# A change to a kernel

A Trainium2 kernel in raw Bass. Each change is traced through the code before it is run; then its result is given, and at the end why.

## The inputs

From the reference program:

~~~python
D_MODEL = 1024
BATCH = 1
SEQ = 256
DEPTH = 2
F32 = jnp.float32
N_EVEN = (DEPTH + 1) // 2
N_ODD = DEPTH // 2
EPS = 1e-6
ROPE_THETA = 500000.0
HG_DIM = 128
HG_WIDTH = D_MODEL // 2
HG_HEADS = HG_WIDTH // HG_DIM
HG_CHUNK = 64
NSA_HD = 64
NSA_WIDTH = D_MODEL // 2
NSA_HEADS = NSA_WIDTH // NSA_HD
NSA_KV = 2
CMP_LEN = 32
CMP_STRIDE = 16
CMP_HIDDEN = 256
SEL_LEN = 64
SEL_TOPN = 8
NSA_WINDOW = 512
NSA_QBLOCK = 64
FORCE_BONUS = 1e4
SWA_HD = 64
SWA_HEADS = D_MODEL // SWA_HD
SWA_KV = 2
SWA_WINDOW = 128
SWA_QBLOCK = 128
N_GROUPS = 4
EXP_PER_GROUP = 8
N_EXPERTS = N_GROUPS * EXP_PER_GROUP
TOP_K = 2
EXPERT_FF = 512
MOE_BLOCK = 256
EV_PROJ = 4 * HG_WIDTH + NSA_WIDTH + 6 * NSA_KV * NSA_HD + 3 * NSA_HEADS
OD_PROJ = SWA_HEADS * SWA_HD + 2 * SWA_KV * SWA_HD
kernel_name = 'hybrid_hgrn2_nsa_swa_hmoe'
~~~

The reference program's inputs, by name, type and shape:

~~~text
x: float32 [1, 256, 1024]
ev_norm: float32 [1, 1024]
ev_w_in: float32 [1, 1024, 3352]
hg_lb_logits: float32 [2, 512]
hg_out_gain: float32 [1, 128]
nsa_q_gain: float32 [1, 64]
nsa_k_gain: float32 [1, 3, 64]
nsa_cmp_pe: float32 [1, 2, 32, 64]
nsa_cmp_w1: float32 [1, 2, 2048, 256]
nsa_cmp_w2: float32 [1, 2, 256, 64]
ev_w_out: float32 [1, 1024, 1024]
od_norm: float32 [1, 1024]
od_w_in: float32 [1, 1024, 1280]
swa_q_gain: float32 [1, 64]
swa_k_gain: float32 [1, 64]
swa_sinks: float32 [1, 16]
od_w_out: float32 [1, 1024, 1024]
moe_norm: float32 [2, 1024]
moe_w_grp: float32 [2, 1024, 4]
moe_b_grp: float32 [2, 4]
moe_w_exp: float32 [2, 1024, 32]
moe_b_exp: float32 [2, 32]
moe_w_gate: float32 [2, 32, 1024, 512]
moe_w_up: float32 [2, 32, 1024, 512]
moe_w_down: float32 [2, 32, 512, 1024]
~~~

## The kernel

This version passes the check below. Parts that the changes do not touch are left out, as marked.

~~~python
from contextlib import ExitStack
import numpy as np
import concourse.bass as bass
from concourse import mybir
P = 128
S = 256
TT = S // P
D = 1024
KD = D // P
EPS = 1e-6
HG_H, HG_D = 4, 128
HGW = HG_H * HG_D
HD = 64
NH, NG = 8, 2
CMP_LEN, CMP_STRIDE, CMP_HID = 32, 16, 256
NCMP = S // CMP_STRIDE - CMP_LEN // CMP_STRIDE + 1
SW_H, SW_G = 16, 2
N_EXP, N_GRP, FF = 32, 4, 512
NR = N_GRP + N_EXP
CAP = 32
QE = 4
# ... lines 22 to 45 stand in the diff
        out[name] = (at, at + n)
        at += n
    return out, at
SMALL, SMALL_N = columns([
    ("g0", KD), ("g1", KD), ("g2", KD), ("g3", KD), ("lb", 2 * HG_H), ("hgg", HG_D),
    ("qg", HD), ("kcg", HD), ("ksg", HD), ("kwg", HD), ("sqg", HD), ("skg", HD),
    ("pe", 2 * CMP_LEN // 2), ("sink", SW_H), ("rb0", NR), ("rb1", NR),
    ("rw0", KD * NR), ("rw1", KD * NR), ("w2", 2 * 2 * HD)])
# ... lines 54 to 56 left out
    ("cadd", TT * 16), ("cmul", TT * 16), ("cos", TT * 8), ("sin", TT * 8), ("ccos", 8), ("csin", 8),
    ("iota", CAP), ("rev", N_EXP), ("bd", 4), ("sum", 64), ("fold", 32), ("thr", MAXP - 1)])
def build(nc, weights, small, table, x_in, out):
    F, I32 = mybir.dt.float32, mybir.dt.int32
    ALU, ACT, AX = mybir.AluOpType, mybir.ActivationFunctionType, mybir.AxisListType
    ctx = ExitStack()
    with ctx:
        def sb(name, shape, dt=F):
# ... lines 65 to 77 stand in the diff
        blocks = side[0][:, 3072:4096].rearrange("p (k l g n) -> p k l g n", k=2, l=CMP_LEN // 2, g=2)
        qT = side[1][:, 0:2048].rearrange("p (a t) -> p a t", a=SW_H // 2)
        kT_lo = side[1][:, 2048:3072].rearrange("p (k t) -> p k t", k=4)
        kT_hi = side[1][:, 3072:4096].rearrange("p (k t) -> p k t", k=4)
        hT = side[2][:, 0:2048].rearrange("p (k t) -> p k t", k=KD)
        prob = side[2][:, 2048:4096].rearrange("p (b c) -> p b c", b=2)
        at = 0
        def piece(shape, names, **sizes):
            nonlocal at
            n = int(np.prod(shape))
            at += n
            return side[3][:, at - n:at].rearrange("p (%s) -> p %s" % (names, names), **sizes)
# ... lines 90 to 95 left out
        assert at <= CW
        scr = sb("scr", [P, TT * 12 * HD])
        gate = sb("gate", [P, TT, NH, 3])
        st = sb("st", [P, 312])
        rank = sb("rank", [P, TT, N_EXP])
        wexp = sb("wexp", [P, TT, N_EXP])
        loop_end = sb("loop_end", [1, 2], I32)
        loop_f = sb("loop_f", [P, 2])
# ... lines 104 to 124 left out
        flat = heads[:, :, :, :].rearrange("p a h d -> p (a h d)")
        kcd = flat[0:16, 768:1024].rearrange("p (g r d) -> p g r d", g=2, r=2)
        pc = flat[:, 1024:1280].rearrange("p (a h n) -> p a h n", a=TT, h=NH)
        rt = flat[:, 1280:1280 + 5 * TT * N_EXP].rearrange("p (r a e) -> p r a e", r=5, a=TT)
        lg = flat[:, 1280 + 5 * TT * N_EXP:1280 + 5 * TT * N_EXP + TT * NR].rearrange("p (a n) -> p a n", a=TT)
        gatherT = probT[:, 0, :].rearrange("p (k c) -> p k c", k=KD)
        yq = probT[:, 1, :]
        scr6 = scr[:, :].rearrange("p (b a c) -> p b a c", b=6, a=2)
# ... lines 133 to 138 stand in the diff
            return TB[0:parts, TABLE[name][0]:TABLE[name][1]]
        ident = tb("id")
        ST, _ = columns([("ssq", 2), ("var", 2), ("rs", 2), ("nt", 8), ("eps", 1), ("lbm", 4), ("lbe", 8),
                         ("lbs", 4), ("lb", 4),
                         ("omlb", 4), ("hs", 32), ("hr", 32), ("nm", 16), ("rmax", 16), ("es", 32), ("rc", 16),
                         ("cm", 16), ("cd", 16), ("gs", 8), ("gr", 8), ("sink8", 16), ("gm", 2),
                         ("ge", 8), ("gsum", 2), ("m1", 2), ("m2", 2), ("w1", 2), ("w2", 2),
                         ("e2", 2), ("gk", 8), ("km", 2), ("cmx", 1), ("over", 8), ("np", 1), ("rcp", 2)])
        def s(name, parts=P):
            return st[0:parts, ST[name][0]:ST[name][1]]
# ... lines 149 to 155 stand in the diff
        x_ready, ssq_ready, rs_ready, xn_ready = sem("x_ready"), sem("ssq_ready"), sem("rs_ready"), sem("xn_ready")
        rs_refined = sem("rs_refined")
        hT_turned, hT_halves = sem("hT_turned"), [sem("hT_first_half"), sem("hT_second_half")]
        lb_sub, lb_exp, lb_ready = sem("lb_sub"), sem("lb_exp"), sem("lb_ready")
        hq_ready, gates_read = sem("hq_ready"), sem("gates_read")
        gate_parts_ready, gates_done = sem("gate_parts_ready"), sem("gates_done")
        raw_done, heads_projected = sem("raw_done"), sem("heads_projected")
        hv_done, hgate_done = sem("hv_done"), sem("hgate_done")
# ... lines 164 to 177 left out
        scored, masked, shifted, exped = sem("scored"), sem("masked"), sem("shifted"), sem("exped")
        prob_turned, probT_ready, pv_done, o_done = (sem("prob_turned"), sem("probT_ready"), sem("pv_done"),
                                                     sem("o_done"))
        hg_o, hg_sq, hg_ssq, hg_rs, cat_ready = (sem("hg_o"), sem("hg_sq"), sem("hg_ssq"), sem("hg_rs"),
                                                 sem("cat_ready"))
        cat_turned, catT_ready, out_done = sem("cat_turned"), sem("catT_ready"), sem("out_done")
        routed, grp_shift, grp_exp, e2_shift, e2_exp = (sem("routed"), sem("grp_shift"), sem("grp_exp"),
                                                        sem("e2_shift"), sem("e2_exp"))
        chosen, ranked, route_ready = sem("chosen"), sem("ranked"), sem("route_ready")
        m_pick, m_pickw_turned, m_pickT = sem("m_pick"), sem("m_pickw_turned"), sem("m_pickT")
# ... lines 188 to 195 left out
        units = even_units + odd_units
        U1 = len(even_units)
# ... lines 198 to 204 left out
        def key_slot(u, h):
            layer, b = units[u][0:2]
            return 2 * b + h // 4 if layer == 0 else h // 8
        def width(u):
            return P if units[u][2] == 0 else S
        def scores_at(u, j):
            w = width(u)
            return PS[:, j * w // 512, j * w % 512:j * w % 512 + w]
        def out_bank(u, j):
            return 4 + j // 4 if units[u][2] == 0 else 4 + u % 2
        block = ctx.enter_context(nc.Block())
        @block.sync
# ... lines 217 to 246 stand in the diff
            sp.wait_ge(stored, 16 * TT)
        @block.gpsimd
        def _(pool):
            pool.memset(s("eps"), EPS).then_inc(zeroed, 1)
            pool.wait_ge(zeroed, 1)
            pool.memset(scT[:, :, :, :], 0.0).then_inc(zeroed, 1)
            pool.wait_ge(zeroed, 2)
            pool.memset(lrest, 0.0).then_inc(zeroed, 1)
# ... lines 255 to 279 left out
                n += 1
                pool.wait_ge(pool_step, n)
                pool.tensor_tensor(a[:, :, 1, :], a[:, :, 1, :], a[:, :, 0, m - 1:m].broadcast_to([P, nb, m]),
                                   ALU.add).then_inc(sums_ready, 1)
                pool.wait_ge(sums_ready, lv)
            for t in range(TT):
                pool.wait_ge(hgate_ready, t + 1)
                pool.tensor_tensor(hgate[:, t, :].rearrange("p (h d) -> p h d", h=HG_H),
# ... lines 288 to 294 stand in the diff
            pool.wait_ge(zeroed, 13)
# ... lines 296 to 305 stand in the diff
                        pe.wait_ge(ident_loaded, 16)
                    pe.wait_ge(xn_ready, t + 1)
                elif u == 2:
                    pe.wait_ge(m_acc[t], iters * 2)
                else:
                    pe.wait_ge(x_ready, 2 * TT * (u // 2) + 2 * t + half + 1)
                source = x if u else xn
                for k in range(4 * half, 4 * half + 4):
                    tr = pe.transpose(PS[:, 2 * t + half, (k % 4) * P:(k % 4 + 1) * P],
                                      source[:, t, k * P:(k + 1) * P], ident)
                tr.then_inc(hT_turned, 1)
            def hT_complete(u, t, half):
                pe.wait_ge(hT_halves[half], TT * u + t + 1)
            def project(w, bank, t, n, ks=range(KD)):
                for k in ks:
                    mm = pe.matmul(PS[:, bank, 0:n], hT[:, k, t * P:(t + 1) * P], w[:, k, 0:n],
                                   start=(k == 0), stop=(k == KD - 1))
                return mm
            def project_T(w, bank0):
                for h in range(HG_H):
                    for k in range(KD):
                        mm = pe.matmul(PS[:, bank0 + h // 2, (h % 2) * S:(h % 2 + 1) * S],
                                       w[:, k, h * P:(h + 1) * P], hT[:, k, :],
                                       start=(k == 0), stop=(k == KD - 1))
                return mm
            def cols(w):
                return w.rearrange("p (k n) -> p k n", k=KD)
# ... lines 333 to 352 left out
            def scores(u):
                if u >= 1:
                    pe.wait_ge(masked, u)
                _, _, t, h0, n = units[u]
# ... lines 357 to 361 left out
                mm.then_inc(scored, 1)
# ... lines 363 to 370 left out
            def values(u):
                _, _, t, h0, n = units[u]
                pe.wait_ge(probT_ready, u + 1)
                before = u - 1 if units[u][2] == 1 and u >= 1 and units[u - 1][2] == 1 else u
# ... lines 375 to 401 left out
                if layer == 1:
                    pe.wait_ge(zeroed, 14)
            def turn_cat(layer, t):
                pe.wait_ge(cat_ready, TT * layer + t + 1)
                b = 0 if t else 6
                for k in range(KD):
                    tr = pe.transpose(PS[:, b + k // 4, (k % 4) * P:(k % 4 + 1) * P],
# ... lines 409 to 415 stand in the diff
                if KD - 1 in ks:
                    mm.then_inc(chunk_done if t else out_done, 1)
            def heads_of(w, q, n):
                return project(w, groups[q][4], groups[q][0], n)
            for t in range(TT):
                for half in range(2):
                    turn_tokens(0, t, half)
# ... lines 423 to 425 left out
            project_T(cols(landed(0)), 4).then_inc(chunk_done, 1)
            project_T(cols(landed(1)), 6).then_inc(chunk_done, 1)
            w = cols(landed(2))
            heads_of(w, 0, 512).then_inc(heads_projected, 1)
            level(0)
            heads_of(w, 1, 512).then_inc(chunk_done, 1)
            level(1)
            w = cols(landed(3))
            pe.wait_ge(logf_ready, 1)
            for c in range(4):
                for k in range(KD):
                    for half in range(2):
                        mm = pe.matmul(PS[half * HD:(half + 1) * HD, 4, c * P:(c + 1) * P],
                                       w[:, k, c * HD:(c + 1) * HD], hT[:, k, half:S:2],
                                       start=(k == 0), stop=(k == KD - 1))
            mm.then_inc(raw_done, 1)
            for k in range(KD):
                j = k % 4
                mm = pe.matmul(PS[32 * j:32 * j + 32, 5, 0:S], w[:, k, 4 * HD:4 * HD + 32], hT[:, k, :],
                               start=(k < 4), stop=(k >= KD - 4))
            mm.then_inc(chunk_done, 1)
# ... lines 447 to 452 left out
            w = cols(landed(4))
            heads_of(w, 2, 512).then_inc(heads_projected, 1)
            level(3)
            heads_of(w, 3, 512).then_inc(chunk_done, 1)
            level(4)
            w1 = [landed(5 + kv).rearrange("p (l n) -> p l n", l=CMP_LEN // 2) for kv in range(2)]
# ... lines 459 to 461 left out
            for l in range(half):
                for kv in range(2):
# ... lines 464 to 468 left out
                    if l == half - 1:
                        mm.then_inc(chunk_done, 1)
# ... lines 471 to 476 left out
            w_values = cols(landed(7))
# ... lines 478 to 495 left out
            project(w_values, 4, 1, 512).then_inc(chunk_done, 1)
# ... lines 497 to 512 left out
            w = cols(landed(8))
# ... lines 514 to 517 left out
            project(w, 7, 1, 512).then_inc(chunk_done, 1)
# ... lines 519 to 555 left out
            out_projection(0, 0, 0, 9, None)
# ... lines 557 to 559 left out
            out_projection(0, 0, 1, 9, None, range(KD // 2))
            turn_cat(0, 1)
            out_projection(0, 0, 1, 9, None, range(KD // 2, KD))
            def router(layer, c, iters):
                out_projection(layer, 1, 0, c, iters)
                u = 2 * layer + 1
                turn_tokens(u, 0, 0)
                turn_tokens(u, 0, 1)
                out_projection(layer, 1, 1, c, iters, range(KD // 2))
                turn_tokens(u, 1, 0)
                out_projection(layer, 1, 1, c, iters, range(KD // 2, KD))
                rw = sm("rw%d" % layer).rearrange("p (k n) -> p k n", k=KD)
                for t in range(TT):
                    for half in range(2):
                        if (t, half) == (1, 1):
                            turn_tokens(u, 1, 1)
                        hT_complete(u, t, half)
                        for k in range(4 * half, 4 * half + 4):
                            mm = pe.matmul(PS[:, 6, t * 64:t * 64 + NR], hT[:, k, t * P:(t + 1) * P], rw[:, k, :],
                                           start=(k == 0), stop=(k == KD - 1))
                mm.then_inc(routed, 1)
                pe.wait_ge(chosen, layer + 1)
                m = rt[:, 0, :, :]
                pe.matmul(PS[:, 7, 0:32], tb("tri"), m[:, 0, :], start=True, stop=True)
                pe.matmul(PS[:, 7, 32:64], tb("tri"), m[:, 1, :], start=True, stop=False)
# ... lines 585 to 596 stand in the diff
                        for t in range(TT):
                            d = 4 * half + k
                            mm = pe.matmul(PS[:, half, k * P:(k + 1) * P], xn[:, t, d * P:(d + 1) * P],
                                           pick[:, t, :], start=(t == 0), stop=(t == TT - 1))
                    mm.then_inc(m_gathered, 1)
                    if half == 0:
                        pe.wait_ge(m_pick, i + 1 + layer)
                        for t in range(TT):
                            tr = pe.transpose(PS[:, 2, t * P:(t + 1) * P], pickw[:, t, :], ident)
                        tr.then_inc(m_pickw_turned, 1)
                pe.wait_ge(m_pickT, i + 1)
                for e in range(QE):
# ... lines 609 to 616 stand in the diff
                            for f in range(4):
# ... lines 618 to 635 stand in the diff
                    if n >= 2:
# ... lines 637 to 665 stand in the diff
            pe.wait_ge(head_sq, G1 + 1)
            heads_of(wq0, G1 + 4, 512).then_inc(chunk_done, 1)
            pe.wait_ge(q_read, 3)
            keys_read(1)
            scores(U1)
            turn_queries(G1 + 3, 2)
            pe.wait_ge(head_sq, G1 + 2)
            heads_of(wq1, G1 + 5, 512).then_inc(chunk_done, 1)
# ... lines 674 to 683 left out
            scores(U1 + 3)
            turn_probs(U1 + 2)
            pe.wait_ge(q_read, 6)
            scores(U1 + 4)
            values(U1 + 2)
            turn_cat(1, 0)
            turn_probs(U1 + 3)
# ... lines 691 to 705 stand in the diff
            def link(ins):
                steps[0] += 1
                ins.then_inc(act_step, 1)
                act.wait_ge(act_step, steps[0])
            def banks(b, n):
                return PS[:, b:b + n, :].rearrange("p b c -> p (b c)")
# ... lines 712 to 720 stand in the diff
                    if t == 0:
                        act.wait_ge(zeroed, 1)
                elif u == 2:
                    act.wait_ge(m_acc[t], iters * 2)
                else:
                    act.wait_ge(x_ready, 2 * TT * (u // 2) + 2 * t + 2)
                act.activation(prob[:, t, :], x[:, t, :], ACT.Square,
                               accum_out=s("ssq")[:, t:t + 1]).then_inc(ssq_ready, 1)
                act.wait_ge(ssq_ready, TT * u + t + 1)
                rsqrt(s("rs")[:, t:t + 1], s("ssq")[:, t:t + 1], rs_ready, 1.0 / D, s("eps"))
            def evacuate_hT(u, t):
# ... lines 732 to 734 left out
                act.wait_ge(hT_turned, 2 * TT * u + 2 * t + half + 1)
# ... lines 736 to 752 left out
            act.wait_ge(chunk_done, 1)
# ... lines 754 to 756 left out
            act.preload_act_table(ACT.Ln)
            act.wait_ge(lb_ready, 1)
            for h in range(HG_H):
                ins = act.activation(lsum[:, h, :], lsum[:, h, :], ACT.Ln, bias=s("lb")[:, h:h + 1],
                                     scale=s("omlb")[:, h:h + 1])
            link(ins)
            act.activation(s("rcp")[:, 0:1], s("eps"), ACT.Copy).then_inc(logf_ready, 1)
# ... lines 764 to 770 stand in the diff
                    act.wait_ge(zeroed, 3)
                else:
                    act.wait_ge(mixed_ready, lv - 1)
                    act.wait_ge(sums_ready, lv - 1)
                a = lsum.rearrange("p h (n b m) -> p (h n) b m", b=2, m=m)
                r = lrest.rearrange("p h (n b m) -> p (h n) b m", b=2, m=m)
                d = decay.rearrange("p (n b m) -> p n b m", b=2, m=m)
                act.activation(d[:, :, 0, :], r[:, :, 0, :], ACT.Exp)
                act.activation(d[:, :, 1, :], a[:, :, 1, :], ACT.Exp).then_inc(decay_ready, 1)
            def take_heads(q, bank_done, count):
                t, lo, hi, _, b = groups[q]
                act.wait_ge(bank_done, count)
# ... lines 783 to 809 left out
            def exps(u):
                act.wait_ge(shifted, u + 1)
                n, b = units[u][4], u % 2
                w = width(u)
                if units[u][0] == 1:
# ... lines 815 to 833 left out
            take_heads(1, chunk_done, 3)
            head_rsqrt(1)
            decays(3)
            act.wait_ge(chunk_done, 4)
# ... lines 838 to 846 left out
            take_heads(3, chunk_done, 5)
# ... lines 848 to 850 left out
            act.wait_ge(chunk_done, 7)
# ... lines 852 to 855 left out
            for half in range(2):
                act.activation(hck[:, half, :, 0:NCMP], hidden[:, 0, half, :, :], ACT.Gelu_apprx_tanh)
                for g in range(2):
                    pre = hidden[:, 1, half, g, :].unsqueeze(1).broadcast_to([P, 4, NCMP])
                    ins = act.activation(hcv[:, half, g, :, 0:NCMP], pre, ACT.Gelu_apprx_tanh)
# ... lines 861 to 871 left out
            act.wait_ge(chunk_done, 8)
# ... lines 873 to 881 left out
            act.wait_ge(chunk_done, 9)
# ... lines 883 to 890 left out
            exps(3)
            act.wait_ge(hg_o, 1)
            act.activation(osq, banks(6, 2), ACT.Square).then_inc(hg_sq, 1)
            evacuate_probs(2)
            act.wait_ge(hg_ssq, 1)
            rsqrt(s("gr"), s("gs"), hg_rs)
            exps(4)
# ... lines 898 to 908 stand in the diff
                evacuate_hT(2 * layer + 1, 1)
                norm(2 * layer + 1, 1)
# ... lines 911 to 953 stand in the diff
            head_rsqrt(G1 + 1)
            take_heads(G1 + 2, heads_projected, 4)
            head_rsqrt(G1 + 2)
            take_heads(G1 + 3, heads_projected, 5)
            evacuate_keys(1)
            evacuate_queries(3, G1 + 2, 1)
            head_rsqrt(G1 + 3)
            take_heads(G1 + 4, chunk_done, took + 2)
# ... lines 962 to 964 left out
            take_heads(G1 + 5, chunk_done, took + 3)
# ... lines 966 to 968 left out
            head_rsqrt(G1 + 5)
            evacuate_probs(U1 + 1)
            exps(U1 + 2)
            evacuate_queries(6, G1 + 5, 7)
            evacuate_probs(U1 + 2)
            exps(U1 + 3)
            exps(U1 + 4)
# ... lines 976 to 987 stand in the diff
            def link(ins):
                steps[0] += 1
                ins.then_inc(dve_step, 1)
                dve.wait_ge(dve_step, steps[0])
            def tt(o, a, b, op):
                return dve.tensor_tensor(o, a, b, op)
            def last(ap, n):
# ... lines 995 to 999 left out
            def mean(v, n, done):
                dve.tensor_scalar(v, v, 1.0 / n, EPS, ALU.mult, ALU.add).then_inc(done, 1)
# ... lines 1002 to 1005 left out
            def norm(u, t):
                dve.wait_ge(ssq_ready, TT * u + t + 1)
# ... lines 1008 to 1015 left out
            def evacuate_hT(u, t):
                half = u % 2
                dve.wait_ge(hT_turned, 2 * TT * u + 2 * t + half + 1)
# ... lines 1019 to 1161 left out
            def front(u):
                layer, _, t, h0, n = units[u]
                w = width(u)
                b = u % 2
                dve.wait_ge(scored, u + 1)
# ... lines 1167 to 1180 left out
            def finish(u):
                layer, br, t, h0, n = units[u]
# ... lines 1183 to 1248 left out
            tt(cat[:, :, 0:HGW], og.rearrange("p (a n) -> p a n", a=TT), hgate, ALU.mult).then_inc(cat_ready, 1)
# ... lines 1250 to 1255 left out
            def add_mixer(layer, t, first_chunk, iters):
                for half in range(2):
                    if t == 0:
                        dve.wait_ge(out_done, 2 * layer + half + 1)
                    else:
                        n = first_chunk + half + 1
                        dve.wait_ge(chunk_done, n if iters is None else iters * QC + n)
# ... lines 1263 to 1269 left out
            dve.memset(s("rcp"), 0.0).then_inc(cat_ready, 1)
# ... lines 1271 to 1276 left out
            def pick_quad(q, n):
                rk = rank[:, :, bass.ds(QE * q, QE)]
# ... lines 1279 to 1282 left out
                tt(pickw[:, :, :].rearrange("p a (e c) -> p a e c", e=QE), pk,
                   last(wexp[:, :, bass.ds(QE * q, QE)], CAP), ALU.mult).then_inc(m_pick, 1)
                dve.tensor_scalar(rk, rk, float(-CAP), None, ALU.add).then_inc(m_lowered, 1)
                dve.wait_ge(m_lowered, n)
            def router(layer, first_chunk, iters, build):
                evacuate_cat(layer, 1)
                add_mixer(layer, 0, first_chunk, iters)
                norm(2 * layer + 1, 0)
                evacuate_hT(2 * layer + 1, 0)
                add_mixer(layer, 1, first_chunk, iters)
                evacuate_hT(2 * layer + 1, 1)
                norm(2 * layer + 1, 1)
                dve.wait_ge(routed, layer + 1)
# ... lines 1296 to 1341 left out
                                                   ALU.add, ALU.mult)
                link(ins)
                pick_quad(0, build)
                link(dve.tensor_reduce(s("cmx"), PS[:, 7, 64:96], AX.X, ALU.max))
                link(tt(s("over")[:, 0:MAXP - 1], s("cmx").broadcast_to([P, MAXP - 1]), tb("thr"), ALU.is_gt))
                link(dve.tensor_reduce(s("np"), s("over")[:, 0:MAXP - 1], AX.X, ALU.add))
                lf = loop_f[:, layer:layer + 1]
                link(dve.tensor_scalar(lf, s("np"), float(QUADS), float(QUADS), ALU.mult, ALU.add))
# ... lines 1350 to 1356 stand in the diff
                    tt(gatherT[:, 4 * half:4 * half + 4, :], PS[:, half, :].rearrange("p (k c) -> p k c", k=4),
                       last(g[:, 4 * half:4 * half + 4], P), ALU.mult).then_inc(m_gatherT, 1)
                pick_quad((i + 1) % QUADS, i + 2 + layer)
                for e in range(QE):
                    b = 2 + e % 2
                    dve.wait_ge(m_silu, QE * i + e + 1)
# ... lines 1363 to 1372 stand in the diff
                    ins.then_inc(m_y, 1)
                for n in range(4):
# ... lines 1375 to 1390 stand in the diff
            for t in range(TT):
                norm(2, t)
            for q in range(G1, G1 + 3):
                head_sums(q)
                normalise_heads(q)
            evacuate_keys(1)
            for q in range(G1 + 3, G1 + 5):
                head_sums(q)
# ... lines 1399 to 1407 left out
            dve.wait_ge(o_done, U1 + 2)
            dve.memset(s("rcp"), 0.0).then_inc(cat_ready, 1)
            front(U1 + 4)
            finish(U1 + 2)
            evacuate_cat(1, 0)
            front(U1 + 5)
            finish(U1 + 3)
            finish(U1 + 4)
# ... lines 1416 to 1423 stand in the diff
    return w.reshape(KD, P, -1, 512).transpose(2, 1, 0, 3).reshape(-1, P, CW)
def rows(v):
    return np.broadcast_to(np.asarray(v).reshape(1, -1), (P, np.asarray(v).size))
def tables():
    i = np.arange(P)
    t = {}
    t["id"] = np.eye(P)
    t["tri"] = i[:, None] < i[None, :]
# ... lines 1432 to 1441 left out
    end = np.arange(16) * CMP_STRIDE + CMP_LEN - 1
    seen = [(end[None, :] <= (a * P + i)[:, None]) & (np.arange(16) < NCMP)[None, :] for a in range(TT)]
# ... lines 1444 to 1447 left out
    cpos = end.astype(np.float32)[:, None] * inv[None, :].astype(np.float32)
# ... lines 1449 to 1462 left out
def kernel(**inputs):
# ... lines 1464 to 1469 left out
    even = [hgf, hgq, np.concatenate([ks, kw, vs, vw], 1), np.concatenate([kc, vc, gt], 1), nq]
    weights = np.empty((N_CHUNKS, P, CW), np.float32)
    c = 0
    for part in even:
        weights[c:c + 1] = chunked(part)
        c += 1
    for kv in range(2):
        weights[c] = a["nsa_cmp_w1"][0, kv].reshape(CMP_LEN // 2, P, CMP_HID).transpose(1, 0, 2).reshape(P, CW)
        c += 1
    for part in (hgi, hgg, a["ev_w_out"][0]):
        q = chunked(part)
        weights[c:c + len(q)] = q
        c += len(q)
    assert c == MOE0
    for layer, base in ((0, MOE0), (1, MOE1)):
        e = weights[base:base + QC * QUADS].reshape(N_EXP, 3, P, CW)
        for n, name in enumerate(("moe_w_gate", "moe_w_up")):
            e[:, n] = a[name][layer].reshape(N_EXP, KD, P, FF).transpose(0, 2, 1, 3).reshape(N_EXP, P, CW)
        e[:, 2] = a["moe_w_down"][layer].reshape(N_EXP, FF // P, P, D).transpose(0, 2, 1, 3).reshape(N_EXP, P, CW)
    sw = a["od_w_in"][0]
    odd = np.concatenate([chunked(sw[:, SW_H * HD:]), chunked(sw[:, :SW_H * HD]), chunked(a["od_w_out"][0])])
    weights[ODD0:MOE1] = odd
# ... lines 1492 to 1502 left out
    for layer in range(2):
        sm["rb%d" % layer] = rows(np.concatenate([a["moe_b_grp"][layer], a["moe_b_exp"][layer]]))
        rw = np.concatenate([a["moe_w_grp"][layer], a["moe_w_exp"][layer]], 1)
        sm["rw%d" % layer] = rw.reshape(KD, P, NR).transpose(1, 0, 2).reshape(P, -1)
# ... lines 1507 to 1509 left out
    arrays = {"weights": weights, "small": small, "table": tables(), "x_in": np.ascontiguousarray(a["x"][0])}
    args = [nc.dram_tensor(n, v.shape, mybir.dt.float32, kind="ExternalInput").ap() for n, v in arrays.items()]
    args.append(nc.dram_tensor("out", (S, D), mybir.dt.float32, kind="ExternalOutput").ap())
    build(nc, *args)
    r = run(nc, [arrays], core_ids=[0])
    return r.results[0]["out"].reshape(1, S, D)
~~~

## The check

Each version is built for the chip and then run in the instruction-level simulator with its race detector on. The run must end, and the outputs must be finite and agree with the reference within bounds. A version can fail by a data race, a semaphore race, a deadlock, NaN or inf, wrong values, a read of memory that it has not written, or a refusal by the build. The simulator fills memory that was never written with NaN and refuses most reads of bytes that still belong to an earlier tile. The race detector takes semaphore waits and drains, with what follows from them, as order. Queue order serves between TensorE's matmuls and transposes, except in the row-tile case below; on another engine it does not order a compute instruction's write after an earlier compute instruction's read, whatever the distance. It also counts as data races, when nothing orders them, two engines on one PSUM bank and 32-partition quadrant, reads included; two matmuls from different row tiles of one tiling mode into one bank and quadrant; and two Pool instructions in which different Q7 cores both read or both write the same 16 partitions, the cores being counted from each operand's start partition. A wait on an engine's compute instruction covers its earlier compute instructions. Most reads of SBUF or PSUM bytes last written under another tensor's name are refused, padding included.

## Change 1, to the kernel above

~~~diff
--- before.py
+++ after.py
@@ -22,24 +22,30 @@
 QUADS = N_EXP // QE
 MAXP = S // CAP
 CW = 4096
-NSLOT = 6
+NRING, NSIDE = 7, 4
+NSLOT = NRING + NSIDE
 EV_CHUNKS, OD_CHUNKS = 11, 5
 QC = 3 * QE
 MOE0 = EV_CHUNKS
 ODD0 = MOE0 + QC * QUADS
 MOE1 = ODD0 + OD_CHUNKS
 N_CHUNKS = MOE1 + QC * QUADS
-SIDE = (6, 7, 8, 9, 10)
-RING_MOE0 = EV_CHUNKS
-RING_ODD = RING_MOE0 - len(SIDE)
-RING_MOE1 = RING_ODD + OD_CHUNKS
+DONE_ODD = EV_CHUNKS
+DONE_MOE = (EV_CHUNKS, EV_CHUNKS + OD_CHUNKS)
+TWICE = 7
+MOE_SLOT = ((4, 5, 6, 0, 1, TWICE, 8, 2, 3, 9, 10, TWICE), (2, 3, 4, 5, 6, TWICE, 8, 0, 1, 9, 10, TWICE))
+ODD_SLOT = (4, 5, 6, 0, 1)
+EARLY = 4
 THETA = 500000.0
 NEG = -1.0e30
 LN_EXP, SILU = "natural_log_exp_and_others", "silu_and_others"
 LEVELS = 9
 THR = CAP
-def ring_number(base, j, first):
-    return base + j - (0 if first and j < SIDE[0] else len(SIDE))
+def even_slot(c):
+    return c % NRING
+def loads_before(slot, layer):
+    even = len([c for c in range(EV_CHUNKS) if even_slot(c) == slot])
+    return even + (1 if layer == 1 and slot in ODD_SLOT else 0)
 def columns(parts):
     at, out = 0, {}
     for name, n in parts:
@@ -65,13 +71,13 @@
             return ctx.enter_context(nc.sbuf_tensor(name, shape, dt))
         def sem(name):
             return ctx.enter_context(nc.semaphore(name))
-        ring = sb("ring", [P, NSLOT, CW])
+        ring = sb("ring", [P, NRING, CW])
         SM = sb("SM", [P, SMALL_N])
         TB = sb("TB", [P, TABLE_N])
         x = sb("x", [P, TT, D])
         xn = sb("xn", [P, TT, D])
         probT = sb("probT", [P, 2, 1024])
-        side = [sb(f"side{n}", [P, CW]) for n in range(len(SIDE))]
+        side = [sb(f"side{n}", [P, CW]) for n in range(NSIDE)]
         hq = side[0][:, 0:1024].rearrange("p (h t) -> p h t", h=HG_H)
         hk = side[0][:, 1024:2048].rearrange("p (h t) -> p h t", h=HG_H)
         scT = side[0][:, 2048:3072].rearrange("p (h a t) -> p h a t", h=HG_H, a=TT)
@@ -133,6 +139,8 @@
         silu, hid, hidT = scr6[:, 0, :, :], scr6[:, 1, :, :], scr6[:, 2, :, :]
         pick, pickw = scr6[:, 3, :, :], scr6[:, 4, :, :]
         pickT = scr[:, 5 * S:6 * S]
+        def buffer(n):
+            return ring[:, n, :] if n < NRING else side[n - NRING][:, :]
         def sm(name, parts=P):
             return SM[0:parts, SMALL[name][0]:SMALL[name][1]]
         def tb(name, parts=P):
@@ -149,7 +157,6 @@
         x_loaded, tables_loaded = [sem(f"x_loaded{t}") for t in range(TT)], sem("tables_loaded")
         ident_loaded, small_loaded = sem("ident_loaded"), sem("small_loaded")
         w_landed = [sem(f"w_landed{i}") for i in range(NSLOT)]
-        side_landed, side_done = [sem(f"side_landed{n}") for n in range(len(SIDE))], sem("side_done")
         chunk_done = sem("chunk_done")
         zeroed = sem("zeroed")
         dve_step, act_step, pool_step = sem("dve_step"), sem("act_step"), sem("pool_step")
@@ -217,30 +224,51 @@
         def _(sp):
             for t in range(TT):
                 sp.dma_start(x[:, t, :], x_in[t * P:(t + 1) * P, :]).then_inc(x_loaded[t], 16)
-            def chunk(c, source, iters=None):
-                if iters is not None:
-                    sp.wait_ge(chunk_done, c - NSLOT + 1 + QC * iters)
-                elif c >= NSLOT:
-                    sp.wait_ge(chunk_done, c - NSLOT + 1)
-                sp.dma_start(ring[:, c % NSLOT, :], source).then_inc(w_landed[c % NSLOT], 16)
-            def quads(base, first, pre, layer):
-                for j in range(QC):
-                    if j not in SIDE:
-                        chunk(ring_number(pre, j, True), weights[base + j], first)
+            def load(slot, source):
+                return sp.dma_start(buffer(slot), source).then_inc(w_landed[slot], 16)
+            def quads(base, first, layer):
+                done, slots = DONE_MOE[layer], MOE_SLOT[layer]
+                at = 0 if first is None else first
+                def row(j, i):
+                    return weights[bass.ds(base + j + QC * (i % QUADS), 1)].rearrange("a p n -> p (a n)")
+                def again(j, i):
+                    sp.wait_ge(chunk_done, done - QC + QC * i + (QC if j == 5 else j + 1))
+                    load(slots[j], row(j, i))
+                def last_of(i):
+                    sp.wait_ge(chunk_done, done + 6 - QC + QC * i)
+                    load(TWICE, row(QC - 1, i + QUADS - 1))
                 sp.wait_ge(route_ready, layer + 1)
                 end = sp.value_load(loop_end[0:1, layer:layer + 1], min_val=QUADS * (layer + 1),
                                     max_val=QUADS * MAXP * (layer + 1))
-                with sp.Fori((0 if first is None else first) + 1, end) as i:
-                    for j in range(QC):
-                        row = base + j + QC * (i % QUADS)
-                        chunk(ring_number(pre, j, False), weights[bass.ds(row, 1)].rearrange("a p n -> p (a n)"), i)
+                with sp.Fori(at + 1, end) as i:
+                    for j in range(EARLY):
+                        again(j, i)
+                    last_of(i)
+                    for j in range(EARLY, QC - 1):
+                        again(j, i)
+                last_of(end)
                 return end
             for c in range(EV_CHUNKS):
-                chunk(c, weights[c])
-            end0 = quads(MOE0, None, RING_MOE0, 0)
+                if c >= NRING:
+                    sp.wait_ge(chunk_done, c - NRING + 1)
+                load(even_slot(c), weights[c])
+            free0 = [(chunk_done, 5), (chunk_done, 6), (chunk_done, 7), (chunk_done, 8), (chunk_done, 9),
+                     (cat_ready, 1), (scored, U1), (chunk_done, 10), (chunk_done, 11), (routed, 1), (m_pick, 1)]
+            for j, (free, count) in enumerate(free0):
+                sp.wait_ge(free, count)
+                load(MOE_SLOT[0][j], weights[MOE0 + j])
+            end0 = quads(MOE0, None, 0)
             for k in range(OD_CHUNKS):
-                chunk(RING_ODD + k, weights[ODD0 + k], end0)
-            end1 = quads(MOE1, end0, RING_MOE1, 1)
+                sp.wait_ge(chunk_done, DONE_ODD - QC + QC * end0 + k + 1)
+                load(ODD_SLOT[k], weights[ODD0 + k])
+            odd = DONE_ODD + QC * end0
+            free1 = [(chunk_done, odd - 4), (chunk_done, odd - 3), (chunk_done, odd + 1), (chunk_done, odd + 2),
+                     (chunk_done, odd + 3), (chunk_done, odd), (scored, len(units)), (chunk_done, odd + 4),
+                     (chunk_done, odd + 5), (routed, 2), (m_pick, end0 + 2)]
+            for j, (free, count) in enumerate(free1):
+                sp.wait_ge(free, count)
+                load(MOE_SLOT[1][j], weights[MOE1 + j])
+            end1 = quads(MOE1, end0, 1)
             for t in range(TT):
                 sp.wait_ge(m_acc[t], end1 * 2)
                 sp.dma_start(out[t * P:(t + 1) * P, :], x[:, t, :]).then_inc(stored, 16)
@@ -288,7 +316,7 @@
                                    hgate[:, t, :].rearrange("p (h d) -> p h d", h=HG_H),
                                    sm("hgg").unsqueeze(1).broadcast_to([P, HG_H, HG_D]),
                                    ALU.mult).then_inc(hgate_gained, 1)
-            pool.wait_ge(side_done, len(SIDE))
+            pool.wait_ge(hT_turned, 2 * TT * 2 + 1)
             pool.memset(kT_lo[64:P, :, :], 0.0).then_inc(zeroed, 1)
             pool.wait_ge(zeroed, 12)
             pool.memset(kT_hi[0:64, :, :], 0.0).then_inc(zeroed, 1)
@@ -296,10 +324,20 @@
             pool.memset(v1[:, :, :, HD:HD + 1], 1.0).then_inc(zeroed, 1)
         @block.tensor
         def _(pe):
-            def landed(c, iters=None):
-                lap = 16 * (c // NSLOT + 1)
-                pe.wait_ge(w_landed[c % NSLOT], lap if iters is None else lap + 16 * (QC // NSLOT) * iters)
-                return ring[:, c % NSLOT, :]
+            def landed(c):
+                pe.wait_ge(w_landed[even_slot(c)], 16 * (c // NRING + 1))
+                return buffer(even_slot(c))
+            def odd_landed(k, iters):
+                slot = ODD_SLOT[k]
+                pe.wait_ge(w_landed[slot], 16 * (loads_before(slot, 0) + 1) + 16 * iters)
+                return buffer(slot)
+            def moe_landed(layer, i, j):
+                slot = MOE_SLOT[layer][j]
+                if slot == TWICE:
+                    pe.wait_ge(w_landed[slot], 32 * i + (16 if j == 5 else 32))
+                else:
+                    pe.wait_ge(w_landed[slot], 16 * (loads_before(slot, layer) + 1) + 16 * i)
+                return buffer(slot)
             def turn_tokens(u, t, half, iters=None):
                 if u == 0:
                     if t == 0:
@@ -409,7 +447,7 @@
                                       cat[:, t, k * P:(k + 1) * P], ident)
                 tr.then_inc(cat_turned, 1)
             def out_projection(layer, t, half, c, iters, ks=range(KD)):
-                w = cols(landed(c + half, iters))
+                w = cols(landed(c + half) if layer == 0 else odd_landed(c + half, iters))
                 if half == 0:
                     pe.wait_ge(catT_ready, 2 * (TT * layer + t + 1))
                 mm = project(w, (4 if t else 6) + half, t, 512, ks)
@@ -585,12 +623,7 @@
                 pe.matmul(PS[:, 7, 32:64], tb("ones"), m[:, 0, :], start=False, stop=True)
                 pe.matmul(PS[:, 7, 64:96], tb("ones"), m[:, 0, :], start=True, stop=False)
                 pe.matmul(PS[:, 7, 64:96], tb("ones"), m[:, 1, :], start=False, stop=True).then_inc(ranked, 1)
-            def quad(layer, i, first, pre):
-                def chunk_of(j):
-                    if first and j in SIDE:
-                        pe.wait_ge(side_landed[j - SIDE[0]], 16 * (layer + 1))
-                        return side[j - SIDE[0]][:, :], side_done
-                    return landed(ring_number(pre, j, first), i), chunk_done
+            def quad(layer, i):
                 pe.wait_ge(m_onehot, i + 1 + layer)
                 for half in range(2):
                     for k in range(4):
@@ -609,8 +642,7 @@
                     b = 2 + e % 2
                     tok = slice(e * CAP, (e + 1) * CAP)
                     for up in range(2):
-                        w, done = chunk_of(3 * e + up)
-                        w = cols(w)
+                        w = cols(moe_landed(layer, i, 3 * e + up))
                         for k in range(KD):
                             if e == 0 and up == 0 and k % 4 == 0:
                                 pe.wait_ge(m_gatherT, 2 * i + 1 + k // 4)
@@ -618,18 +650,17 @@
                                 mm = pe.matmul(PS[f * CAP:(f + 1) * CAP, b, up * P:(up + 1) * P],
                                                gatherT[:, k, tok], w[:, k, f * P:(f + 1) * P],
                                                start=(k == 0), stop=(k == KD - 1))
-                        mm.then_inc(done, 1)
+                        mm.then_inc(chunk_done, 1)
                     pe.wait_ge(m_hid, QE * i + e + 1)
                     pe.transpose(PS[:, b, 2 * P:3 * P], hid[:, e % 2, :], ident).then_inc(m_hid_turned, 1)
-                    w, done = chunk_of(3 * e + 2)
-                    w = w.rearrange("p (f n) -> p f n", f=4)
+                    w = moe_landed(layer, i, 3 * e + 2).rearrange("p (f n) -> p f n", f=4)
                     pe.wait_ge(m_hidT, QE * i + e + 1)
                     for f in range(4):
                         for q in range(4):
                             mm = pe.matmul(PS[q * CAP:(q + 1) * CAP, 4 + e % 2, 0:256],
                                            hidT[:, e % 2, f * CAP:(f + 1) * CAP],
                                            w[:, f, q * 256:(q + 1) * 256], start=(f == 0), stop=(f == 3))
-                    mm.then_inc(done, 1)
+                    mm.then_inc(chunk_done, 1)
                 pe.wait_ge(m_y, 2 * QE * i + 2 * QE)
                 for n in range(4):
                     t, half = n // 2, n % 2
@@ -637,29 +668,28 @@
                         pe.wait_ge(m_acc[0], 2 * i + n - 1)
                     pe.matmul(PS[:, 6 + n % 2, :], pickT[:, t * P:(t + 1) * P],
                               yq[:, half * 512:(half + 1) * 512], start=True, stop=True).then_inc(m_comb, 1)
-            def experts(layer, first, pre):
-                quad(layer, first, True, pre)
+            def experts(layer, first):
+                quad(layer, first)
                 pe.wait_ge(route_ready, layer + 1)
                 end = pe.value_load(loop_end[0:1, layer:layer + 1], min_val=QUADS * (layer + 1),
                                     max_val=QUADS * MAXP * (layer + 1))
                 with pe.Fori(first + 1, end) as i:
-                    quad(layer, i, False, pre)
+                    quad(layer, i)
                 return end
             router(0, 9, None)
-            end0 = experts(0, 0, RING_MOE0)
+            end0 = experts(0, 0)
             for t in range(TT):
                 for half in range(2):
                     turn_tokens(2, t, half, end0)
             for t in range(TT):
                 for half in range(2):
                     hT_complete(2, t, half)
-            c0 = RING_ODD
-            w = cols(landed(c0, end0))
+            w = cols(odd_landed(0, end0))
             heads_of(w, G1, 256).then_inc(heads_projected, 1)
             heads_of(w, G1 + 1, 256).then_inc(chunk_done, 1)
-            wq0 = cols(landed(c0 + 1, end0))
+            wq0 = cols(odd_landed(1, end0))
             heads_of(wq0, G1 + 2, 512).then_inc(heads_projected, 1)
-            wq1 = cols(landed(c0 + 2, end0))
+            wq1 = cols(odd_landed(2, end0))
             heads_of(wq1, G1 + 3, 512).then_inc(heads_projected, 1)
             turn_keys(1)
             turn_queries(G1 + 2, 1)
@@ -691,15 +721,15 @@
             scores(U1 + 5)
             values(U1 + 3)
             turn_probs(U1 + 4)
-            out_projection(1, 0, 0, c0 + 3, end0)
+            out_projection(1, 0, 0, 3, end0)
             turn_probs(U1 + 5)
             values(U1 + 4)
             values(U1 + 5)
-            out_projection(1, 0, 1, c0 + 3, end0, range(KD // 2))
+            out_projection(1, 0, 1, 3, end0, range(KD // 2))
             turn_cat(1, 1)
-            out_projection(1, 0, 1, c0 + 3, end0, range(KD // 2, KD))
-            router(1, c0 + 3, end0)
-            experts(1, end0, RING_MOE1)
+            out_projection(1, 0, 1, 3, end0, range(KD // 2, KD))
+            router(1, 3, end0)
+            experts(1, end0)
         @block.scalar
         def _(act):
             steps = [0]
@@ -712,9 +742,6 @@
             def rsqrt(dst, src, done, scale=1.0, bias=0.0):
                 link(act.activation(dst, src, ACT.Ln, bias=bias, scale=scale))
                 act.activation(dst, dst, ACT.Exp, scale=-0.5).then_inc(done, 1)
-            def fill_side(layer, n, free, count):
-                act.wait_ge(free, count)
-                act.dma_start(side[n][:, :], weights[(MOE0, MOE1)[layer] + SIDE[n]]).then_inc(side_landed[n], 16)
             def norm(u, t, iters=None):
                 if u == 0:
                     act.wait_ge(x_loaded[t], 16)
@@ -764,7 +791,6 @@
             act.preload_act_table_set(LN_EXP)
             act.wait_ge(chunk_done, 2)
             act.activation(hq[:, :, :].rearrange("p h t -> p (h t)"), banks(6, 2), ACT.Copy).then_inc(hq_ready, 1)
-            act.dma_start(side[4][:, :], weights[MOE0 + SIDE[4]]).then_inc(side_landed[4], 16)
             def decays(lv):
                 m = 1 << (lv - 1)
                 if lv == 1:
@@ -898,11 +924,9 @@
             evacuate_probs(3)
             evacuate_cat(0, 0)
             exps(5)
-            fill_side(0, 0, cat_ready, 1)
-            fill_side(0, 1, scored, U1)
             evacuate_probs(4)
             evacuate_probs(5)
-            def router(layer, build):
+            def router(layer):
                 evacuate_cat(layer, 1)
                 norm(2 * layer + 1, 0)
                 evacuate_hT(2 * layer + 1, 0)
@@ -911,43 +935,37 @@
                 act.wait_ge(grp_shift, layer + 1)
                 act.activation(s("ge"), s("ge"), ACT.Exp).then_inc(grp_exp, 1)
                 act.wait_ge(e2_shift, layer + 1)
-                fill_side(layer, 2, routed, layer + 1)
                 act.activation(s("e2"), s("e2"), ACT.Exp).then_inc(e2_exp, 1)
-                fill_side(layer, 3, m_pick, build)
-            def products_done(layer, i, first, pre, j):
-                if first and j in SIDE:
-                    act.wait_ge(side_done, len(SIDE) * layer + SIDE.index(j) + 1)
-                else:
-                    act.wait_ge(chunk_done, ring_number(pre, j, first) + 1 + QC * i)
-            def quad(layer, i, first, pre):
+            def products_done(layer, i, j):
+                act.wait_ge(chunk_done, DONE_MOE[layer] + j + 1 + QC * i)
+            def quad(layer, i):
                 act.wait_ge(m_pickw_turned, i + 1)
                 act.activation(pickT[:, :], PS[:, 2, 0:S], ACT.Copy).then_inc(m_pickT, 1)
                 for e in range(QE):
-                    products_done(layer, i, first, pre, 3 * e + 1)
+                    products_done(layer, i, 3 * e + 1)
                     act.activation(silu[:, e % 2, :], PS[:, 2 + e % 2, 0:P], ACT.Silu).then_inc(m_silu, 1)
-                    products_done(layer, i, first, pre, 3 * e + 2)
+                    products_done(layer, i, 3 * e + 2)
                     for q in range(2):
                         ins = act.activation(yq[e * CAP:(e + 1) * CAP, q * 256:(q + 1) * 256],
                                              PS[q * CAP:(q + 1) * CAP, 4 + e % 2, 0:256], ACT.Copy)
                     ins.then_inc(m_y, 1)
-            def experts(layer, first, pre):
+            def experts(layer, first):
                 act.preload_act_table_set(SILU)
-                quad(layer, first, True, pre)
+                quad(layer, first)
                 act.wait_ge(route_ready, layer + 1)
                 end = act.value_load(loop_end[0:1, layer:layer + 1], min_val=QUADS * (layer + 1),
                                      max_val=QUADS * MAXP * (layer + 1))
                 with act.Fori(first + 1, end) as i:
-                    quad(layer, i, False, pre)
+                    quad(layer, i)
                 return end
-            router(0, 1)
-            end0 = experts(0, 0, RING_MOE0)
+            router(0)
+            end0 = experts(0, 0)
             act.preload_act_table_set(LN_EXP)
             for t in range(TT):
                 evacuate_hT(2, t)
             for t in range(TT):
                 norm(2, t, end0)
-            fill_side(1, 4, side_done, len(SIDE))
-            took = end0 * QC + RING_ODD
+            took = end0 * QC + DONE_ODD
             take_heads(G1, heads_projected, 3)
             head_rsqrt(G1)
             take_heads(G1 + 1, chunk_done, took + 1)
@@ -976,12 +994,10 @@
             evacuate_cat(1, 0)
             evacuate_probs(U1 + 3)
             exps(U1 + 5)
-            fill_side(1, 0, cat_ready, 1)
-            fill_side(1, 1, scored, len(units))
             evacuate_probs(U1 + 4)
             evacuate_probs(U1 + 5)
-            router(1, end0 + 2)
-            experts(1, end0, RING_MOE1)
+            router(1)
+            experts(1, end0)
         @block.vector
         def _(dve):
             steps = [0]
@@ -1350,7 +1366,7 @@
                 if layer == 1:
                     link(tt(lf, lf, loop_f[:, 0:1], ALU.add))
                 dve.tensor_copy(loop_end[0:1, layer:layer + 1], lf[0:1, :]).then_inc(route_ready, 1)
-            def quad(layer, i, first, pre):
+            def quad(layer, i):
                 g = sm("g%d" % (2 * layer + 1))
                 for half in range(2):
                     dve.wait_ge(m_gathered, 2 * i + half + 1)
@@ -1363,10 +1379,7 @@
                     tt(hid[:, e % 2, :], silu[:, e % 2, :], PS[:, b, P:2 * P], ALU.mult).then_inc(m_hid, 1)
                     dve.wait_ge(m_hid_turned, QE * i + e + 1)
                     dve.tensor_copy(hidT[:, e % 2, :], PS[:, b, 2 * P:3 * P]).then_inc(m_hidT, 1)
-                    if first and 3 * e + 2 in SIDE:
-                        dve.wait_ge(side_done, len(SIDE) * layer + SIDE.index(3 * e + 2) + 1)
-                    else:
-                        dve.wait_ge(chunk_done, ring_number(pre, 3 * e + 2, first) + 1 + QC * i)
+                    dve.wait_ge(chunk_done, DONE_MOE[layer] + 3 * e + 3 + QC * i)
                     for q in range(2, 4):
                         ins = dve.tensor_copy(yq[e * CAP:(e + 1) * CAP, q * 256:(q + 1) * 256],
                                               PS[q * CAP:(q + 1) * CAP, 4 + e % 2, 0:256])
@@ -1375,16 +1388,16 @@
                     dve.wait_ge(m_comb, 4 * i + n + 1)
                     xs = x[:, n // 2, (n % 2) * 512:(n % 2 + 1) * 512]
                     tt(xs, xs, PS[:, 6 + n % 2, :], ALU.add).then_inc(m_acc[n // 2], 1)
-            def experts(layer, first, pre):
-                quad(layer, first, True, pre)
+            def experts(layer, first):
+                quad(layer, first)
                 dve.wait_ge(route_ready, layer + 1)
                 end = dve.value_load(loop_end[0:1, layer:layer + 1], min_val=QUADS * (layer + 1),
                                      max_val=QUADS * MAXP * (layer + 1))
                 with dve.Fori(first + 1, end) as i:
-                    quad(layer, i, False, pre)
+                    quad(layer, i)
                 return end
             router(0, 9, None, 1)
-            end0 = experts(0, 0, RING_MOE0)
+            end0 = experts(0, 0)
             link(dve.tensor_scalar(s("sink8"), sm("sink"), float(HD ** 0.5), None, ALU.mult))
             for t in range(TT):
                 evacuate_hT(2, t)
@@ -1416,8 +1429,8 @@
             finish(U1 + 5)
             dve.wait_ge(o_done, U1 + 6)
             dve.memset(s("rcp"), 0.0).then_inc(cat_ready, 1)
-            router(1, RING_ODD + 3, end0, end0 + 2)
-            experts(1, end0, RING_MOE1)
+            router(1, DONE_ODD + 3, end0, end0 + 2)
+            experts(1, end0)
 def chunked(w):
     n = w.shape[1]
     w = np.pad(w, ((0, 0), (0, -n % 512)))
~~~

### Trace

1. Hunks in order.
- Constants: a ring of 6 plus 5 sides becomes `NRING, NSIDE = 7, 4`. `MOE_SLOT`, `ODD_SLOT`, `TWICE = 7`, `DONE_MOE` and `loads_before` replace `ring_number`.
- Allocation: `ring` gains a slot and `side[4]` goes. `buffer(n)` maps slots 7..10 to side[0]..side[3].
- Semaphores: `side_landed` and `side_done` go; `w_landed` has 11 entries.
- SP: all weight loads are now issued here, with `free0`, `free1`, `again` and `last_of`.
- Pool: the memset guard becomes `hT_turned >= 9`.
- PE: `landed`, `odd_landed` and `moe_landed` compute the landing counts; every product increments `chunk_done`.
- ACT: `fill_side` and all its calls go; `products_done` counts `chunk_done` only.
- DVE: one `chunk_done` wait per expert; the arguments shrink.

2. Space and names. Before: 6 + 5 = 11 buffers of 4096 fp32. After: 7 + 4 = 11, so the total is unchanged. `side[4]` was reached only through fills and `chunk_of`, and both are gone. `buffer(7)` is `side[0][:, :]`, the same tensor that the activation views slice.

3. Even loads. Slots are c%7, so c=7,8,9,10 go to slots 0,1,2,3 after `chunk_done` 1,2,3,4, the products of c=0..3. `landed(7)` waits for 16*(7//7+1)=32 on slot 0, its second load. Each reload follows the consumer of the previous load, so two loads never mix on one semaphore.

4. Layer 0 first quad. j=0 goes to slot 4, last read by c=4: count 5. j=1 and 2 go to slots 5 and 6: counts 6 and 7. j=3 and 4 go to slots 0 and 1, last c=7 and 8: counts 8 and 9. j=7 and 8 go to slots 2 and 3, last c=9 and 10: counts 10 and 11. All match `free0`. Landing for slot 0 is 16*(2+1)=48, its third load; for slot 4 it is 32, its second.

5. Loop trips. For i=1, `again(0)` waits for 11-12+12+1=12, the product of j=0 in trip 0. `last_of(1)` waits for 11+6-12+12=17, the product of j=5, then loads row 11 of (1+7)%8=0. That raises slot 7 from 16 to 32, which `moe_landed(0,0,11)` awaits. `again(5,1)` waits for 11+12=23, the product of j=11. Trip 4 has slot 7 at 144 for j=5 and 160 for j=11, equal to 32*4+16 and +32. After the loop `last_of(end)` brings chunk 11 of trip end-1. Could SP block PE? Before `last_of(1)` only j=0..3 of the next trip are requested, with waits up to 15, and PE reaches 17 without chunk 11. No cycle there.

6. Layer 1. Odd chunk k waits for 11-12+12*end0+k+1, the product of layer 0's j=k, whose slots 4,5,6,0,1 equal `ODD_SLOT`. With odd=11+12*end0, slot 2 (old j=7) frees at odd-4, slot 3 at odd-3, slots 4,5,6,0,1 at odd+1..odd+5, and slot 7 (old j=11) at odd. `free1` has these. Slot 0 landing is 16*(3+1)+16*end0: two even loads, end0 MoE loads, one odd load, then this one. `DONE_MOE[1]`=16 fits 11+5.

7. Pool guard. `hT_turned` has 4 for u=0 and 4 for u=1, so 9 is the first turn of u=2. PE issues that after all layer 0 quads, and TensorE matmuls complete in program order by the Trainium skill's tensor engine page. All of layer 0's reads of side[1] and side[3] are over, and no later trip of layer 0 loads slots 8..10. The memsets are covered.

8. The fills that moved queues. Formerly ACT issued `fill_side(layer, 2, routed, layer + 1)` after its own `norm(2 * layer + 1, 1)` and the waits on `grp_shift` and `e2_shift`. Now SP issues it after `(routed, 1)` alone. Which accesses of side[2] did the ACT position cover? `prob = side[2][:, 2048:4096]` holds two blocks of 1024, so `prob[:, 1, :]` is columns 3072..4095. ACT norm writes it: `act.activation(prob[:, t, :], x[:, t, :], ACT.Square, accum_out=...)`.

9. Does `routed` imply that Square is finished? ACT's router runs `evacuate_hT(2 * layer + 1, 1)` and then `norm(2 * layer + 1, 1)`. On PE, u=1 turns `source = x if u else xn`, so the turns await `x_ready`, not `xn_ready`. The last router matmuls await `hT_complete(1, 1, half)`, that is `hT_halves` >= 4, which the evacuations give. ACT's share comes from an instruction before its Square. DVE's `evacuate_hT(2 * layer + 1, 1)` also precedes its `norm`, where `ssq_ready` is awaited. Thus `routed` covers `norm(1, 0)` but not the Square of `norm(1, 1)`.

10. Could another SP wait supply the order? Before slot 9's load SP has waited on `chunk_done` up to 11, `cat_ready` 1, `scored` U1 and `routed` 1. All lie before or beside router matmuls; none follows `ssq_ready` 4. The waits on `m_pick` and `route_ready`, which do follow the norm, come after `load(9, ...)`. So the DMA writes all 4096 columns of side[2] while ACT's Square into columns 3072..4095 has no order with it. The body of ACT's `evacuate_hT` is partly left out, but it stands before the norm call, so it cannot cover that later instruction. The same holds in layer 1 with `(routed, 2)`.

11. Remaining fills. Side[3] waits on `m_pick`, which DVE raises after the exps it awaits, so ACT's norm is behind it. Side[1] waits on `scored` U1, PE's last read of queries and keys. Side[0] waits on the same `cat_ready` 1 as before; the lines between on ACT write prob and cat copies, not side[0]. No second gap shows.

12. Weighing. Slot arithmetic, landing counts and loop order close. One fault stands: the load of layer 0's chunk j=9 into side[2] against ACT's scratch Square in `prob[:, 1, :]`, unordered on every schedule since no semaphore path joins them. If Square landed late the weights would also be spoiled, but the race detector should speak first. The forecast is a data race on side[2].

Verdict before the run: it fails with a data race (chance of passing: 5 in 100).

### Result

The version failed with a data race.

~~~text
RaceCondition: Single-core race (core 0)
WRITE(side2) without proper synchronization with prior op WRITE(side2) which is Activation instruction #136, but this WRITE is only synchronized with Activation instructions through #135. The current op is SDMA packets on HWDGE queue of SP (qSPDynamicHW) engines 0,1,2,3,4,5,6,7,8,9,10,11,12,13,14,15 (#22 on engine 0).
Prior Instruction I-3495 : ACT Activation wait:S[x_ready]>=4 out=[dt.float32@side2_set+3072:[[4096, 128], [1, 1024]], dt.float32@st_set+1:[[312, 128], [1, 1]]] in=[dt.float32@x_set+1024:[[2048, 128], [1, 1024]], 0, 1, 0] func=ActivationFunctionType.Square  update:S[ssq_ready]++1
Current Instruction I-88 :  SP DMACopy wait:S[routed]>=1 out=[dt.float32@side2_set:[[4096, 128], [1, 4096]]] in=[dt.float32@weights_set+10485760:[[4096, 128], [1, 4096]]] queue=qSPDynamicHW mode=Copy oob_is_err=True cce_op=AluOpType.bypass single_packet=False ant_dge_precooked=True  update:S[w_landed9]+=16
~~~

## Trying a fix

Steps 8 to 10 found it: Activation #136 is the Square into side2 column 3072; SP's DMACopy I-88, waiting on `routed` >= 1, overwrites it. `e2_shift`, which ACT awaited before the old fill, restores that order; `(routed, 2)` needs the same.

~~~diff
--- before.py
+++ after.py
@@ -254,5 +254,5 @@
                 load(even_slot(c), weights[c])
             free0 = [(chunk_done, 5), (chunk_done, 6), (chunk_done, 7), (chunk_done, 8), (chunk_done, 9),
-                     (cat_ready, 1), (scored, U1), (chunk_done, 10), (chunk_done, 11), (routed, 1), (m_pick, 1)]
+                     (cat_ready, 1), (scored, U1), (chunk_done, 10), (chunk_done, 11), (e2_shift, 1), (m_pick, 1)]
             for j, (free, count) in enumerate(free0):
                 sp.wait_ge(free, count)
@@ -265,5 +265,5 @@
             free1 = [(chunk_done, odd - 4), (chunk_done, odd - 3), (chunk_done, odd + 1), (chunk_done, odd + 2),
                      (chunk_done, odd + 3), (chunk_done, odd), (scored, len(units)), (chunk_done, odd + 4),
-                     (chunk_done, odd + 5), (routed, 2), (m_pick, end0 + 2)]
+                     (chunk_done, odd + 5), (e2_shift, 2), (m_pick, end0 + 2)]
             for j, (free, count) in enumerate(free1):
                 sp.wait_ge(free, count)
~~~

DVE awaits `ssq_ready` in its norm and then `routed`; it likely raises `e2_shift` after both, in lines left out. SP's wait then covers ACT's Square and PE's last reads of hT in both layers. No count or space changes, and nothing before `e2_shift` needs slot 9's load, so no cycle appears. The remaining risk is a second race hidden behind the first, for the run stopped before the loops and layer 1. Chance of passing: 83 in 100.

The patched version passed the check.

The run confirms that both patched loads of slot 9 are now ordered well enough for the check; the two edits were not tested apart, and nothing ran on a chip. The patch cures the fault but adds more order than the printed accesses need: `routed` together with `ssq_ready` at 4, and at 8 in layer 1, would cover them. The load stands behind `e2_shift` again, as it did on ACT before the change. Where `e2_shift` is raised was inferred from left-out lines, as the forecast says with "likely".

## Why change 1 failed

The rule is the check's: two accesses to the same bytes on different engines or queues, at least one of them a write, need a wait or a drain, with what follows from it, between them. The Trainium skill's overview page calls unsynchronised access to the same memory a real hazard. Before the change ACT issued this fill itself, behind the norm's own `act.wait_ge(ssq_ready, TT * u + t + 1)`. On a chip a late Square could overwrite landed gate weights of expert 3; not run.

The trace in hindsight. The forecast was right. Step 9 decided it: it showed that `routed` "covers `norm(1, 0)` but not the Square of `norm(1, 1)`". Step 10 holds too, and names the pair of writes that the message reports. The counts recompute: slot 0 landing 48, `last_of(1)` 17, hT halves 4, pool guard 9. Step 11 leans on left-out lines: the body of `exps` for `side[0]`, and the DVE lines before `pick_quad` for `side[3]`. The patched version keeps those waits, so the doubts are settled for this check. The layer 1 twin that step 10 names was not reported, likely because the first race ended the run; the repair covers it with `(e2_shift, 2)`.

To carry over. When a DMA moves from the queue of a compute engine to another queue, list every wait and scratch write that stood before it on the old queue. Then check that the waits it has left, taken together, follow every conflicting access: the reads and writes of the bytes that a load overwrites, or the writes of the bytes that a store reads, through scratch views such as `prob` too.
